# A change to a kernel

A Trainium2 kernel in raw Bass. Each change is traced through the code before it is run; then its result is given, and at the end why.

## The inputs

From the reference program:

~~~python
D_MODEL = 1024
BATCH = 1
SEQ = 512
DEPTH = 1
D_FF = 2816
D_PLE = 256
D_GMLP = D_MODEL
N_SGU_GROUPS = 4
CHUNK = 128
D_POOL = D_MODEL
POOL_WINDOWS = (2, 4, 8, 16)
N_POOL_GROUPS = len(POOL_WINDOWS)
D_IN = 2 * D_GMLP + D_POOL + 2 * D_MODEL
EPS = 1e-6
PLE_DIM = 256
D_MIX = D_MODEL
HEAD_DIM = 64
RMS_EPS = 1e-6
CONV_W = D_MIX // 4
CONV_K = 3
NSA_HEADS = 6
NSA_KV_HEADS = 2
NSA_GROUP = NSA_HEADS // NSA_KV_HEADS
NSA_W = NSA_HEADS * HEAD_DIM
NSA_KV_W = NSA_KV_HEADS * HEAD_DIM
CMP_BLOCK = 32
CMP_STRIDE = 16
SLC_BLOCK = 64
SLC_TOPK = 16
WIN = 512
Q_BLOCK = 128
FORCE_SCORE = 1e4
DIL_PAIRS = ((128, 1), (512, 4), (2048, 16))
DIL_HEADS_PER_PAIR = 2
DIL_HEADS = DIL_HEADS_PER_PAIR * len(DIL_PAIRS)
DIL_W = DIL_HEADS * HEAD_DIM
DIL_BLOCK = 128
IN_SIZES = ((CONV_W,) * 4
            + (NSA_W,) + (NSA_KV_W,) * 6
            + (NSA_HEADS * 3, NSA_W)
            + (DIL_W,) * 4)
D_IN_2 = sum(IN_SIZES)
_drawn_inputs = setup_inputs
def setup_inputs(seed=0):
    out = dict(first_inputs(seed))
    for name, value in second_inputs(seed + 1).items():
        if name != "x":
            out[name + "_2"] = value
    return out
def setup_inputs(seed=0):
    import zlib
    import numpy as np
    out = dict(_drawn_inputs(seed))
    spreads = {}
    factors = {'ffn1_pre_g': 4.346,
     'ffn1_post_g': 6.114,
     'mix_pre_g': 3.965,
     'sgu_norm_g': 23.774,
     'sgu_b': 8.0,
     'pool_scale': 6.094,
     'mix_post_g': 4.649,
     'ffn2_pre_g': 7.28,
     'ffn2_post_g': 8.0,
     'ple_pre_g': 8.0,
     'ple_post_g': 5.193,
     'norm_mix_2': 3.697,
     'conv_b_2': 34.098,
     'cmp_pe_2': 3.257,
     'p_2': 4.297,
     'w_ple_gate_2': 6.116,
     'w_ple_proj_2': 4.275}
    for name, (base, spread) in spreads.items():
        noise = np.random.default_rng([zlib.crc32(name.encode()), seed]).standard_normal(out[name].shape)
        drawn = base * np.exp(spread * noise) if base else spread * noise
        out[name] = __import__('jax').numpy.asarray(drawn.astype(out[name].dtype))
    for name, factor in factors.items():
        out[name] = (out[name] * factor).astype(out[name].dtype)
    return out
~~~

## The kernel

This version passes the check below. Parts that the changes do not touch are left out, as marked.

~~~python
from contextlib import ExitStack
import concourse.bass as bass
from concourse import mybir
F32 = mybir.dt.float32
F32R = mybir.dt.float32r
BF16 = mybir.dt.bfloat16
ALU = mybir.AluOpType
ACT = mybir.ActivationFunctionType
AX = mybir.AxisListType.X
T = 512
D = 1024
FF = 2816
KD = D // 128
NEG = -1.0e30
EPS = 1e-6
NRAW = 3
NSPLIT = 3
AHEAD = 2
COLS = [("ffn1_pre_g", 8), ("ffn1_post_g", 8), ("mix_pre_g", 8), ("sgu_norm_g", 8), ("pool_scale", 8),
        ("mix_post_g", 8), ("ffn2_pre_g", 8), ("ffn2_post_g", 8), ("ple_pre_g", 8), ("ple_post_g", 8),
        ("norm_mix_2", 8), ("norm_final_2", 8), ("conv_w_2", 6), ("conv_b_2", 2)]
class Queue:
    def __init__(self, sem):
        self.sem, self.count, self.items, self.met = sem, 0, [], {}
    def put(self, make, *after, inc=True):
        waits = []
        for tok in flat(after):
            key = tok[0].name
            if self.met.get(key, 0) < tok[1]:
                self.met[key] = tok[1]
                waits.append(tok)
        self.items.append((waits, make, self.sem if inc else None))
        if inc:
            self.count += 1
            return (self.sem, self.count)
        return None
    def run(self, eng):
        for waits, make, sem in self.items:
            for s, v in waits:
                eng.wait_ge(s, v)
            ins = make(eng)
            if sem is not None:
                ins.then_inc(sem, 1)
def flat(toks):
    for t in toks:
        if t is None:
            continue
        if isinstance(t, list):
            yield from flat(t)
        else:
            yield t
def now(*toks):
    last = {}
    for s, v in flat(toks):
        if s.name not in last or last[s.name][1] < v:
            last[s.name] = (s, v)
    return list(last.values())
class Ring:
    def __init__(self, aps):
        self.aps, self.free, self.at = aps, [[] for _ in aps], 0
    def take(self):
        i = self.at % len(self.aps)
        self.at += 1
        return i, self.aps[i], self.free[i]
class Operand:
    def __init__(self, hi, lo, first=0):
        self.hi, self.lo, self.first = hi, lo, first
        n = hi.shape[1]
        self.ready = [[] for _ in range(n)]
        self.early = [[] for _ in range(n)]
        self.war = [[] for _ in range(n)]
def two_blocks(nc, a, out):
    ctx = ExitStack()
    with ctx:
        def sem(name):
            return ctx.enter_context(nc.semaphore(name))
        base, top = 16512, 229344
        place = {"at": base}
        def at(name, shape, dt, offset):
            return nc.alloc_sbuf_tensor_at(name, shape, dt, offset=offset)
        def sb(name, shape, dt):
            n = 1
            for s in shape[1:]:
                n *= s
            n *= 2 if dt == BF16 else 4
            o = place["at"]
            place["at"] = o + (n + 31) // 32 * 32
            assert place["at"] <= top, (name, place["at"] - top)
            return at(name, shape, dt, o), o
# ... lines 90 to 96 left out
        f, f_o = sb("f", [128, KD, T], F32)
        raw, _ = sb("raw", [128, NRAW, 1024], F32)
        whi, _ = sb("whi", [128, NSPLIT, 1024], F32R)
        wlo, _ = sb("wlo", [128, NSPLIT, 1024], F32R)
# ... lines 101 to 158 left out
        G = [ctx.enter_context(nc.psum_tensor(f"G{i}", [128, T], F32)) for i in range(4)]
        X = [ctx.enter_context(nc.psum_tensor(f"X{i}", [128, T], F32)) for i in range(4)]
        gfree = [[] for _ in range(4)]
        xfree = [[] for _ in range(4)]
        pe, dve, sca, pool, sp = (Queue(sem(n)) for n in ("s_pe", "s_dve", "s_act", "s_pool", "s_sp"))
        raw_sem = [sem(f"s_raw{i}") for i in range(NRAW)]
        s_out = sem("s_out")
        n_sem = [0]
        def load(q, dst, src, *after):
            n_sem[0] += 1
            s = sem(f"s_ld{n_sem[0]}")
            q.put(lambda e: e.dma_start(dst, src).then_inc(s, 16), *after, inc=False)
            return (s, 16)
        def mm(o, lhs, rhs, start, stop, *after, inc=False):
            return pe.put(lambda e: e.matmul(o, lhs, rhs, start=start, stop=stop), *after, inc=inc)
        def tr(o, i, idn, *after, inc=False):
            return pe.put(lambda e: e.transpose(o, i, idn), *after, inc=inc)
        def act(o, i, fn, *after, **kw):
            return sca.put(lambda e: e.activation(o, i, fn, **kw), *after)
        def copy(q, o, i, *after):
            if q is sca:
                return act(o, i, ACT.Copy, *after)
            return q.put(lambda e: e.tensor_copy(o, i), *after)
        def tt(q, o, i0, i1, op, *after):
            return q.put(lambda e: e.tensor_tensor(o, i0, i1, op), *after)
        def stt(o, i0, s, i1, op0, op1, *after):
            return dve.put(lambda e: e.scalar_tensor_tensor(o, i0, s, i1, op0, op1), *after)
        def ts(q, o, i, s1, s2, op0, op1, *after):
            if s2 is None:
                return q.put(lambda e: e.tensor_scalar(o, i, s1, None, op0), *after)
            return q.put(lambda e: e.tensor_scalar(o, i, s1, s2, op0, op1), *after)
        def red(o, i, op, *after, **kw):
            return dve.put(lambda e: e.tensor_reduce(o, i, AX, op, **kw), *after)
        def rec(o, i, *after):
            return dve.put(lambda e: e.reciprocal(o, i), *after)
# ... lines 194 to 196 left out
        units = []
        split_done, pe_done = [], []
        sent = [0]
        raw_count = [0] * NRAW
        raw_tok = []
        def add_units(pieces_of, nk, wid):
            first = len(units)
            for k0 in range(0, nk, 2):
                units.append((pieces_of(k0, min(2, nk - k0)), min(2, nk - k0), wid))
            return (first, nk, wid)
        def plain(w, parts, row0=0):
            def pieces(k0, n):
                o, got = 0, []
                for c0, c1 in parts:
                    src = w[row0 + k0 * 128:row0 + (k0 + n) * 128, c0:c1].rearrange("(k p) c -> p k c", p=128)
                    got.append((0, 128, 0, n, o, c1 - c0, src))
                    o += c1 - c0
                return got
            return pieces
        def send(j):
            pieces, nk, wid = units[j]
            s = j % NRAW
            after = split_done[j - NRAW] if j >= NRAW else []
            v = raw[:, s, 0:nk * wid].rearrange("p (k c) -> p k c", k=nk)
            for p0, p1, k0, n, o, c, src in pieces:
                dst = v[p0:p1, k0:k0 + n, o:o + c] if o is not None else c(v[p0:p1, k0])
                sp.put(lambda e, dst=dst, src=src: e.dma_start(dst, src).then_inc(raw_sem[s], 16), after, inc=False)
                raw_count[s] += 16
            raw_tok.append((raw_sem[s], raw_count[s]))
        def split(j):
            pieces, nk, wid = units[j]
            n = nk * wid
            r, d = j % NRAW, j % NSPLIT
            used = pe_done[j - NSPLIT] if j >= NSPLIT else None
            hi = act(whi[:, d, 0:n], raw[:, r, 0:n], ACT.Copy, raw_tok[j], used)
            split_done.append([hi])
            lows.append((j, wlo[:, d, 0:n], raw[:, r, 0:n], whi[:, d, 0:n].bitcast(F32), [hi, raw_tok[j], used]))
        lows = []
        def low_parts():
            while lows:
                j, o, w, hi, after = lows.pop(0)
                split_done[j].append(tt(dve, o, w, hi, ALU.subtract, after))
        reach = [0]
        def ahead(n):
            low_parts()
            while len(split_done) <= min(n + reach[0], len(units) - 1):
                while sent[0] <= min(len(split_done) + NRAW - 1, len(units) - 1):
                    low_parts()
                    send(sent[0])
                    sent[0] += 1
                split(len(split_done))
        background = []
        def pump():
            while background:
                try:
                    next(background[0])
                    return
                except StopIteration:
                    background.pop(0)
        def drain_background():
            while background:
                pump()
        def gemm(group, x, tiles, by_token=False, order=None, pumps=(), hooks=None, ks=None):
            first, nk, wid = group
            done = [None] * tiles
            order = order or list(range(tiles))
            for u in range(0, nk, 2):
                n = first + u // 2
                ahead(n)
                if lows and lows[0][0] <= n:
                    low_parts()
                d = n % NSPLIT
                kn = min(2, nk - u)
                tok = None
                for ti, m in enumerate(order):
                    for kk in range(kn):
                        k = ks[u + kk] if ks else u + kk
                        wv = [w[:, d, kk * wid:(kk + 1) * wid] for w in (whi, wlo)]
                        xv = [v[:, x.first + k, :] for v in (x.hi, x.lo)]
                        for wi, xi in ((0, 0), (1, 0), (0, 1)):
                            if by_token:
                                o, lhs, rhs = G[m][:, 0:wid], xv[xi][:, m * 128:(m + 1) * 128], wv[wi]
                            else:
                                lhs = wv[wi][:, m * 128:(m + 1) * 128]
                                o, rhs = G[m][:, :], xv[xi]
                            s, e = u + kk == 0 and wi + xi == 0, u + kk == nk - 1 and xi == 1
                            inc = (kk == kn - 1 and xi == 1) and (u + kk == nk - 1 or ti == tiles - 1)
                            tok = mm(o, lhs, rhs, s, e, split_done[n], (x.ready if xi else x.early)[x.first + k],
                                     gfree[m] if s else None, inc=inc)
                            if e:
                                done[m] = tok
                    low_parts()
                    if ti in pumps:
                        pump()
                    if hooks and (u, ti) in hooks:
                        hooks[u, ti]()
                pe_done.append(tok)
            for k in range(nk):
                x.war[x.first + k] = [pe_done[-1]]
            return done
        at_bank = [0]
        def gemm_tile(n):
            b = at_bank[0] % 2
            at_bank[0] += 1
            ahead(n)
            d = n % NSPLIT
            for k in range(KD):
                for wi, xi in ((0, 0), (1, 0), (0, 1)):
                    w, x = (whi, wlo)[wi][:, d, k * 128:(k + 1) * 128], (XO.hi, XO.lo)[xi][:, k, :]
                    s, e = k == 0 and wi + xi == 0, k == KD - 1 and xi == 1
                    t = mm(G[b][:, :], w, x, s, e, split_done[n], (XO.ready if xi else XO.early)[k], gfree[b] if s else None, inc=e)
                if k % 2:
                    pump()
                if k == 3:
                    low_parts()
            pe_done.append(t)
            for k in range(KD):
                XO.war[k] = [t]
            return b, t
        def split_tile(i, t, tok, x, k):
            hi = act(x.hi[:, k, :], t, ACT.Copy, tok, x.war[k])
            lo = tt(dve, x.lo[:, k, :], t, x.hi[:, k, :].bitcast(F32), ALU.subtract, hi, x.war[k])
            x.early[k], x.ready[k] = [hi], [hi, lo]
            if i is not None:
                tmps.free[i] = [lo]
        XO, AO, BO = Operand(xh, xl), Operand(ah, al), Operand(bh, bl)
        PO = Operand(bh, bl, 4)
        A = a
        plan = {}
        def ffn_units(name, wg, wu, wd):
            for hf, (g0, g1) in enumerate(((0, 6), (6, 11))):
                for g in range(g0, g1):
                    c = g * 256
                    def pieces(k0, n, c=c):
                        return [(0, 128, 0, n, o, 256,
                                 w[k0 * 128:(k0 + n) * 128, c:c + 256].rearrange("(k p) c -> p k c", p=128))
                                for o, w in ((0, wg), (256, wu))]
                    plan[name, "gu", g] = add_units(pieces, KD, 512)
                for c in range(2):
                    plan[name, "dn", hf, c] = add_units(plain(wd, [(c * 512, c * 512 + 512)], g0 * 256),
                                                        2 * (g1 - g0), 512)
        def two(name, w, nk, c0=0):
            for c in range(2):
                plan[name, c] = add_units(plain(w, [(c0 + c * 512, c0 + c * 512 + 512)]), nk, 512)
        def inter(names):
            for c in range(2):
                for name, w, nk, c0 in names:
                    plan[name, c] = add_units(plain(w, [(c0 + c * 512, c0 + c * 512 + 512)]), nk, 512)
        ffn_units("ffn1", A["ffn1_w_gate"][0], A["ffn1_w_up"][0], A["ffn1_w_down"][0])
        win = A["w_in"][0]
        two("v", win, KD, D)
        two("u", win, KD, 0)
        two("c", win, KD, 2 * D)
        inter([("ga", win, KD, 3 * D), ("oa", A["w_out_a"][0], KD, 0)])
        inter([("gb", win, KD, 4 * D), ("ob", A["w_out_b"][0], KD, 0)])
        two("wo", A["w_o"][0], KD)
        ffn_units("ffn2", A["ffn2_w_gate"][0], A["ffn2_w_up"][0], A["ffn2_w_down"][0])
        for name, c in (("pp", 0), ("pg", 0), ("pg", 1), ("pp", 1)):
            w, nk = (A["ple_w_proj"][0], 2) if name == "pp" else (A["ple_w_gate"][0], KD)
            plan[name, c] = add_units(plain(w, [(c * 512, c * 512 + 512)]), nk, 512)
        w2 = A["w_in_2"][0]
        for name, parts in (("dq", [(2578, 2962)]), ("dk", [(2962, 3346)]), ("dv", [(3346, 3730)]),
                            ("vg", [(1792, 1920), (2048, 2194)])):
            plan[name] = add_units(plain(w2, parts), KD, sum(c1 - c0 for c0, c1 in parts))
        def column(*parts):
            o, got = 0, []
            for c0, c1 in parts:
                got.append((0, 128, 0, KD, o, c1 - c0, w2[:, c0:c1].rearrange("(k p) c -> p k c", p=128)))
                o += c1 - c0
            units.append((got, KD, 128))
            return len(units) - 1
        def pair_column(c0, r_):
            return column(*[(c0 + 192 * g + 64 * r_, c0 + 192 * g + 64 * r_ + 64) for g in range(2)])
        tiles_in = [(("q", r_), pair_column(1024, r_)) for r_ in range(3)]
        tiles_in += [(("kv", n), column((c, c + 128))) for n, c in enumerate((1408, 1536, 1664, 1920))]
        tiles_in += [(("nz", r_), pair_column(2194, r_)) for r_ in range(3)]
        tiles_in += [((n, m), column((c + 128 * m, c + 128 * m + 128))) for n, c in (("b", 0), ("c", 256))
                     for m in range(2)]
        tiles_in += [((n, m), column((c + 128 * m, c + 128 * m + 128))) for m in range(2)
                     for n, c in (("h", 512), ("z", 768))]
        tiles_in += [(("dz", m), column((3730 + 128 * m, 3858 + 128 * m))) for m in range(3)]
        wout2 = A["w_out_2"][0]
        out2_k = [0, 1, 2, 3, 5, 6, 7, 4]
        def wout_pieces(c0):
            def rows(p0, p1, k, r0):
                return (p0, p1, k, 1, 0, 512, wout2[r0:r0 + p1 - p0, c0:c0 + 512].rearrange("p (k c) -> p k c", k=1))
            def pieces(k0, n):
                got = []
                for i, k in enumerate(out2_k[k0:k0 + n]):
                    if 2 <= k < 5:
                        got += [rows(64 * g, 64 * g + 64, i, 256 + 192 * g + 64 * (k - 2)) for g in range(2)]
                    else:
                        got.append(rows(0, 128, i, k * 128))
                return got
            return pieces
        for c in range(2):
            plan["out2", c] = add_units(wout_pieces(c * 512), KD, 512)
        inter([("pg2", A["w_ple_gate_2"][0], KD, 0), ("pp2", A["w_ple_proj_2"][0], 2, 0)])
        xrow = f[:, :, :].rearrange("p k t -> p (k t)").rearrange("p (i c) -> p i c", i=4)
        grow = tmp_t[0:8, 3, 0:128]
        g_tok = load(sp, grow, A["ffn1_pre_g"][0].rearrange("(a c) -> a c", c=128))
        x_tok = []
        for n in range(4):
            x_tok.append(load(sp, xrow[:, :, n * 256:(n + 1) * 256],
                              A["x"][0].rearrange("(i p) c -> p i c", p=128)[:, :, n * 256:(n + 1) * 256]))
            if n < 3:
                send(n)
                sent[0] += 1
        colat, r = {}, 0
        for name, n in COLS:
            colat[name] = r
            r += n
        def col(name, m):
            return cols[:, colat[name] + m:colat[name] + m + 1]
        k1 = pool.put(lambda e: e.memset(ident[:, :], 0.0))
        k_id = pool.put(lambda e: e.affine_select(out=ident[:, :], in_=ident[:, :], compare_op=ALU.not_equal, fill=1.0,
                                                  base=0, pattern=[[-1, 128]], channel_multiplier=1), k1)
        k_ones = pool.put(lambda e: e.memset(ones[:, :], 1.0))
        k_eps = pool.put(lambda e: e.memset(eps[:, :], EPS))
        k_g = tr(X[2][:, 0:8], grow, ident[0:8, 0:8], g_tok, k_id, inc=True)
        k_cols = copy(dve, cols[:, 0:8], X[2][:, 0:8], k_g)
        xfree[2] = [k_cols]
        tmps.free[3] = [k_g]
        def lo(k):
            XO.ready[k] = [stt(XO.lo[:, k, :], h[:, k, :], col("ffn1_pre_g", k), XO.hi[:, k, :].bitcast(F32), ALU.mult,
                               ALU.subtract, XO.early[k])]
        h_tok = [None] * KD
        f_tok = [None] * KD
        def turn(k):
            b = k % 2
            for i in range(4):
                t = tr(X[b][:, i * 128:(i + 1) * 128], xrow[:, i, k * 128:(k + 1) * 128], ident[:, :],
                       x_tok[k // 2], k_id, xfree[b], inc=(i == 3))
            h_tok[k] = copy(dve, h[:, k, :], X[b][:, :], t)
            xfree[b] = [h_tok[k]]
            XO.early[k] = [act(XO.hi[:, k, :], h[:, k, :], ACT.Copy, h_tok[k], k_cols, scale=col("ffn1_pre_g", k))]
            f_tok[:] = [[t] for _ in range(KD)]
        for k in range(4):
            turn(k)
            if k:
                lo(k - 1)
            if k == 1:
                split(0)
            if k == 2:
                low_parts()
        lo(3)
        hs = [h[:, m, :] for m in range(KD)]
        fs = [f[:, m, :] for m in range(KD)]
        def sqrt_soon():
            act(lnr[:, 0:1], eps[:, 0:1], ACT.Sqrt, k_eps)
        class Sums:
            def __init__(self):
                self.first, self.acc, self.k_acc = True, None, None
            def gather(self, tile, tok):
                if self.acc is None:
                    self.ai, self.acc, fr = acts.take()
                    self.k_acc = act(self.acc, tile, ACT.Square, tok, fr)
                    return
                i, s, fr = sqs.take()
                k = act(s, tile, ACT.Square, tok, fr)
                self.k_acc = tt(pool, self.acc, self.acc, s, ALU.add, k, self.k_acc)
                sqs.free[i] = [self.k_acc]
            def gathered(self, last=False):
                acts.free[self.ai] = [self.total(self.acc, self.k_acc, last)]
            def add(self, tile, tok, last=False, ring=sqs):
                i, s, fr = ring.take()
                ring.free[i] = [self.total(s, act(s, tile, ACT.Square, tok, fr), last)]
            def total(self, s, k, last):
                for i in range(4):
                    self.t = mm(X[0][:, i:i + 1], s[:, i * 128:(i + 1) * 128], ones[:, 0:1], self.first and i == 0,
                                last and i == 3, k, k_ones, xfree[0] if self.first else None, inc=(i == 3))
                self.first = False
                return self.t
            def factor(self):
                k = act(rtok[:, :], X[0][:, 0:4], ACT.Sqrt, self.t, k_eps, rtok_free[0], bias=eps[:, 0:1],
                        scale=1.0 / D)
                xfree[0] = [k]
                self.rt = rec(rtok[:, :], rtok[:, :], k)
                rtok_free[0] = [self.rt]
            def diagonal(self):
                self.si, self.s, fr = sqs.take()
                self.dg = []
                for i in range(4):
                    o, r = self.s[:, i * 128:(i + 1) * 128], rtok[:, i:i + 1]
                    if i % 2:
                        self.dg.append(act(o, ident[:, :], ACT.Copy, self.rt, fr, scale=r))
                    else:
                        self.dg.append(ts(dve, o, ident[:, :], r, None, ALU.mult, None, self.rt, fr))
                rtok_free[0] = now(self.dg)
            def spread(self):
                for i in range(4):
                    t = mm(X[1][:, i * 128:(i + 1) * 128], ones[:, :], self.s[:, i * 128:(i + 1) * 128], True, True,
                           self.dg[i], xfree[1], inc=(i == 3))
                sqs.free[self.si] = [t]
                return t
        rtok_free = [None]
        class Stats(Sums):
            def tile(self, m):
                self.gather(hs[m], h_tok[m])
            def hooks(self):
                def last():
                    self.gathered(True)
                    self.factor()
                    self.diagonal()
                def end():
                    t = self.spread()
                    self.k = copy(dve, rpre[:, :], X[1][:, :], t)
                    xfree[1] = [self.k]
                return {(6, 0): last, (6, 2): end}
        def operand_hi(m, gain, tok):
            XO.early[m] = [act(XO.hi[:, m, :], hs[m], ACT.Copy, tok, k_cols, XO.war[m], scale=gain)]
        def operand_lo(m, gain):
            k = stt(XO.lo[:, m, :], hs[m], gain, XO.hi[:, m, :].bitcast(F32), ALU.mult, ALU.subtract, XO.early[m],
                    XO.war[m])
            XO.ready[m] = [k]
        class First(Stats):
            def pair(self, k):
                turn(k)
                split(len(split_done))
                turn(k + 1)
                lo(k)
                low_parts()
                lo(k + 1)
            def all(self):
                self.pair(6)
                reach[0] = AHEAD
                for m in range(KD):
                    self.tile(m)
            def hooks(self):
                return {(0, 0): lambda: self.pair(4), (2, 1): self.all, **Stats.hooks(self)}
        class Post(Sums):
            def __init__(self):
                Sums.__init__(self)
                self.toks = [None] * KD
                self.between = lambda: None
                self.k = None
            def tile(self, j, tok):
                self.toks[j] = tok
                if j < 4:
                    self.gather(fs[j], tok)
                else:
                    self.add(fs[j], tok, j == KD - 1, sqs if j < 6 else acts)
            def hooks(self):
                return {(6, 0): self.gathered}
            def factors(self):
                self.factor()
                self.diagonal()
            def along(self):
                self.k = self.spread()
            def end(self, gain, then):
                if self.k is None:
                    self.factors()
                    self.along()
                k = self.k
                st = Stats()
                for m in range(KD):
                    s = stt(fs[m], fs[m], gain(m), X[1][:, :], ALU.mult, ALU.mult, k, self.toks[m], k_half)
                    h_tok[m] = tt(dve, hs[m], hs[m], fs[m], ALU.add, s, h_tok[m])
                    f_tok[m] = [h_tok[m]]
                    operand_hi(m, col(then, m), h_tok[m])
                    st.tile(m)
                    if m == 0:
                        self.between()
                    if m:
                        operand_lo(m - 1, col(then, m - 1))
                    if m == 4:
                        ahead(len(split_done) - AHEAD)
                    if m == 5:
                        low_parts()
                operand_lo(KD - 1, col(then, KD - 1))
                xfree[1] = [s]
                return st
        def ffn(name, st, post_n, then, pumps=(), fill=None):
            hid = lambda i: (AO, i) if i < 8 else (BO, i - 8)
            toks = [None] * KD
            post = Post()
            for hf, (g0, g1) in enumerate(((0, 6), (6, 11))):
                for g in range(g0, g1):
                    done = gemm(plan[name, "gu", g], XO, 4, order=[0, 2, 1, 3], hooks=st.hooks() if g == 0 else None,
                                pumps=pumps if g else ())
                    made = []
                    for p in range(2):
                        si, s, fr = acts.take()
                        k = tt(dve, s, G[p][:, :], rpre[:, :], ALU.mult, st.k, done[p], fr)
                        gfree[p] = [k]
                        k1 = act(s, s, ACT.Silu, k)
                        i, t, fr = tmps.take()
                        k = tt(dve, t, G[2 + p][:, :], rpre[:, :], ALU.mult, done[2 + p], fr)
                        gfree[2 + p] = [k]
                        k = tt(pool, t, t, s, ALU.mult, k1, k)
                        acts.free[si] = [k]
                        made.append((i, t, k))
                    for p, (i, t, k) in enumerate(made):
                        split_tile(i, t, k, *hid(2 * (g - g0) + p))
                nk = 2 * (g1 - g0)
                both = Both(AO, BO, nk)
                for c in range(2):
                    done = gemm(plan[name, "dn", hf, c], both, 4, hooks=post.hooks() if hf and c else None)
                    if hf and c:
                        sqrt_soon()
                    def take(m, hf=hf, c=c, done=done):
                        j = 4 * c + m
                        if hf == 0:
                            toks[j] = act(fs[j], G[m][:, :], ACT.Copy, done[m], f_tok[j])
                        else:
                            toks[j] = tt(dve, fs[j], G[m][:, :], fs[j], ALU.add, done[m], toks[j])
                        gfree[m] = [toks[j]]
                        if hf:
                            post.tile(j, toks[j])
                    if fill and hf and c:
                        fill(take, post)
                    else:
                        for m in range(4):
                            take(m)
                both.close()
            return post.end(lambda m: half[:, 8 * post_n + m:8 * post_n + m + 1], then)
        class Both:
            def __init__(self, p, q, n):
                self.p, self.q, self.n, self.first = p, q, n, 0
                self.early, self.ready = p.early + q.early, p.ready + q.ready
                self.war = [None] * 16
                self.hi, self.lo = Pair(p.hi, q.hi), Pair(p.lo, q.lo)
            def close(self):
                for k in range(self.n):
                    (self.p if k < 8 else self.q).war[k % 8] = self.war[k]
        class Pair:
            def __init__(self, p, q):
                self.p, self.q = p, q
            def __getitem__(self, at):
                return self.p[at] if at[1] < 8 else self.q[:, at[1] - 8, :]
        k_idb = k_inv = k_mc = k_mb = k_md = k_cm = k_half = k_wst = sgb_t = pw_t = None
        def prepare():
            nonlocal k_idb, k_inv, k_mc, k_mb, k_md, k_cm, k_half, k_wst, sgb_t, pw_t, k_cols
            ti, rows, fr = tmps.take()
            g_toks = []
            for name, n in COLS:
                src = A[name][0].rearrange("k (a c) -> (k a) c", c=128) if name == "conv_w_2" else \
                    (A[name] if name == "norm_final_2" else A[name][0]).rearrange("(a c) -> a c", c=128)
                g_toks.append(load(sp, rows[colat[name]:colat[name] + n, 0:128], src, fr))
            ws_t = load(pool, wsr[:, :, :], A["sgu_w"][0].rearrange("g t s -> t g s"))
            sgb_t = load(pool, sgub[:, :, :].rearrange("p g t -> p (g t)"),
                         A["sgu_b"].rearrange("a g t -> a (g t)").partition_broadcast(128))
            pw_t = load(pool, poolw[:, :, :, :], A["pool_w"][0].rearrange("g (k p) d -> p g k d", p=128))
            for g in range(4):
                k_ws = pool.put(lambda e, g=g: e.affine_select(out=wsr[:, g, :], in_=wsr[:, g, :], pattern=[[-1, 128]],
                                                               channel_multiplier=1, compare_op=ALU.is_ge, fill=0.0,
                                                               base=0), ws_t)
            k_idb = copy(pool, identb[:, :], ident[:, :], k_id)
            for t in range(15):
                k_inv = pool.put(lambda e, t=t: e.memset(inv[:, t:t + 1], 1.0 / (t + 1)))
            yield
            yield
            yield
            k_g = tr(X[2][:, 0:104], rows[0:104, 0:128], ident[0:104, 0:104], g_toks, xfree[2], inc=True)
            k_cols = copy(dve, cols[:, :], X[2][:, 0:104], k_g)
            xfree[2] = [k_cols]
            tmps.free[ti] = [k_g]
            k_half = [ts(dve, half[:, 8 * n:8 * n + 8], cols[:, colat[w]:colat[w] + 8], 0.5, None, ALU.mult, None,
                         k_cols) for n, w in enumerate(("ffn1_post_g", "ffn2_post_g"))]
            yield
            for g in range(4):
                t = tr(X[2][:, g * 128:(g + 1) * 128], wsr[:, g, :], ident[:, :], k_ws, xfree[2], inc=(g == 3))
            k_wst = copy(dve, wst[:, :, :].rearrange("p g s -> p (g s)"), X[2][:, :], t)
            xfree[2] = [k_wst]
            yield
            zero = scr[:, 0, 0:128]
            k_z = pool.put(lambda e: e.memset(zero, 0.0))
            keep = dict(compare_op=ALU.is_ge, fill=NEG, base=0)
            k_mc = pool.put(lambda e: e.affine_select(out=mcaus[:, :], in_=zero, pattern=[[-1, 128]],
                                                      channel_multiplier=1, **keep), k_z)
            k_mb = pool.put(lambda e: e.affine_select(out=mband[:, 0, :], in_=zero, pattern=[[1, 128]],
                                                      channel_multiplier=-1, **keep), k_z)
            k_mb = copy(pool, mband[:, 1, :], mcaus[:, :], k_mc)
            zc = scr[:, 0, 0:124].rearrange("p (i n) -> p i n", i=4)
            k_cm = pool.put(lambda e: e.affine_select(out=mcmp[:, :, :], in_=zc, pattern=[[128, 4], [-16, 31]],
                                                      channel_multiplier=1, compare_op=ALU.is_ge, fill=NEG, base=-31), k_z)
            k_md = []
            for n, (d, md) in enumerate(((4, md4), (16, md16))):
                o = scr[0:d, 1, n * 128:n * 128 + 128].rearrange("p (a b) -> p a b", b=d)
                kz = pool.put(lambda e, o=o: e.memset(o, 0.0))
                ko = pool.put(lambda e, o=o, d=d: e.affine_select(out=o, in_=o, compare_op=ALU.not_equal, fill=1.0, base=0,
                                                                  pattern=[[0, 128 // d], [1, d]],
                                                                  channel_multiplier=-1), kz)
                oh = scr[0:d, 1, n * 128:n * 128 + 128]
                kp = mm(X[3][:, n * 128:n * 128 + 128], oh, oh, True, True, ko, inc=True)
                mt = scr[:, 0, 128 + n * 128:256 + n * 128]
                kd = ts(dve, mt, X[3][:, n * 128:n * 128 + 128], -1.0, -NEG, ALU.add, ALU.mult, kp)
                k0 = copy(pool, md[:, 0, :], mt, kd)
                k_md.append(pool.put(lambda e, md=md, mt=mt: e.affine_select(
                    out=md[:, 1, :], in_=mt, pattern=[[-1, 128]], channel_multiplier=1, **keep), kd))
                xfree[3] = [kd]
            for k in range(4):
                BO.war[k] = now(t, k_md, k_cm, kp)
            yield
        background.append(prepare())
        st = ffn("ffn1", First(), 0, "mix_pre_g", pumps=(3,))
        k_ln = [None] * 4
        v_tok = [[None, None] for _ in range(4)]
        for c in range(2):
            done = gemm(plan["v", c], XO, 4, by_token=True, hooks=st.hooks() if c == 0 else None)
            for i in range(4):
                v = vtok[:, i, c * 512:(c + 1) * 512]
                v_tok[i][c] = act(v, G[i][:, :], ACT.Gelu_apprx_tanh, done[i], f_tok, st.rt, scale=rtok[:, i:i + 1])
                gfree[i] = [v_tok[i][c]]
                k_bn = dve.put(lambda e, i=i, c=c, v=v: e.bn_stats(bnst[:, i, c, :], v), v_tok[i][c])
        rtok_free[0] = now(rtok_free, v_tok)
        for i in range(4):
            k_ag = dve.put(lambda e, i=i: e.bn_aggr(mv[:, i, :], bnst[:, i, :, :]), k_bn)
        k = act(lnr[:, :], mv[:, :, 1], ACT.Sqrt, k_ag, k_eps, bias=eps[:, 0:1])
        k_lr = rec(lnr[:, :], lnr[:, :], k)
        for i in range(4):
            k_ln[i] = ts(dve, vtok[:, i, :], vtok[:, i, :], mv[:, i, 0:1], lnr[:, i:i + 1], ALU.subtract, ALU.mult,
                         k_lr, v_tok[i])
        def sgu(j, si, u, k_u):
            b = 1 + j % 2
            for i in range(4):
                t = mm(X[b][:, i * 128:(i + 1) * 128], vtok[:, i, j * 128:(j + 1) * 128], wst[:, j // 2, :],
                       True, True, k_ln, k_wst, xfree[b], inc=(i == 3))
            ti, s, fr = tmps.take()
            bb = sgub[:, j // 2, :].unsqueeze(1).to_broadcast([128, 4, 128])
            k = stt(s.rearrange("p (i t) -> p i t", i=4), X[b][:, :].rearrange("p (i t) -> p i t", i=4),
                    col("sgu_norm_g", j), bb, ALU.mult, ALU.add, t, sgb_t, fr)
            xfree[b] = [k]
            k = tt(pool, s, s, u, ALU.mult, k, k_u)
            acts.free[si] = [k]
            split_tile(ti, s, k, AO, j)
            k_sgu[0] = t
            yield
# ... lines 725 to 753 left out
        def windows(c):
            for m in range(4):
                j = 4 * c + m
                gi = j // 2
                w = 2 << gi
                lo, src, k = 0, cpad[:, m, :], [k_c[m], k_csum[0]]
                for n in range(gi + 1):
                    dst, sh = csum[:, n % 2, :], 1 << n
                    lo += sh
                    k = [tt(pool, dst[:, lo:528], src[:, lo:528], src[:, lo - sh:528 - sh], ALU.add, k)]
                    src = dst
                yield
# ... lines 766 to 787 left out
        def gated(gname, oname, x, use, st, hooks=({}, {}), soon=False):
            for c in range(2):
# ... lines 790 to 812 left out
                for m in range(4):
# ... lines 814 to 817 left out
                    acts.free[si] = [k]
                while later:
                    later.pop(0)()
        later = []
        def use_a(j, ps, s, toks):
            y_tok[j] = tt(dve, fs[j], ps, s, ALU.mult, toks, k_cend, k_sgu)
            return y_tok[j]
        def use_b(j, ps, s, toks):
            ti, t, fr = tmps.take()
            k0 = tt(dve, t, ps, s, ALU.mult, toks, fr)
            k = tt(pool, t, t, fs[j], ALU.add, k0, y_tok[j])
            f_tok[j] = [k]
            tmps.free[ti] = None
            later.append(lambda: split_tile(ti, t, k, AO, j))
            return k0
# ... lines 833 to 835 left out
        for c in range(2):
# ... lines 837 to 839 left out
            for m in range(4):
# ... lines 841 to 843 left out
                post.tile(j, k)
        st = post.end(lambda m: col("mix_post_g", m), "ffn2_pre_g")
        def embed(k_p, *after):
            for k in range(2):
                for i in range(4):
                    t = tr(X[3][:, i * 128:(i + 1) * 128], prow[:, i, k * 128:(k + 1) * 128], ident[:, :],
                           k_p, xfree[3], inc=(i == 3))
                ti, s, fr = tmps.take()
                kc = copy(dve, s, X[3][:, :], t, fr)
                xfree[3] = [kc]
                PO.war[4 + k] = now(*after)
                split_tile(ti, s, kc, PO, 4 + k)
                yield
            BO.war[6] = BO.war[7] = [t]
# ... lines 858 to 861 left out
            def rest():
                take(2)
                take(3)
                post.factors()
# ... lines 866 to 868 left out
            def store_e():
                for m in range(4):
                    k_e[m] = act(emb[:, m, :], G[m][:, :], ACT.Copy, done[m])
                    gfree[m] = [k_e[m]]
# ... lines 873 to 875 left out
        def use_p(j, ps, s, tk):
            if ps is None:
                ps = emb[:, j, :]
            k = tt(dve, fs[j], ps, s, ALU.mult, tk, f_tok, k_e)
            post.tile(j, k)
            return k
# ... lines 882 to 885 left out
        def store(done, dst, *after, scale=None):
            got = []
            for m, d in enumerate(dst):
                got.append(stt(d, G[m][:, :], scale[m] if scale else 1.0, rpre[:, :], ALU.mult, ALU.mult, st.k, done[m],
                               *after))
                gfree[m] = [got[-1]]
            return got
# ... lines 893 to 906 left out
        def stats(n):
            o = n_stat[0]
            n_stat[0] += n
            assert o + n <= 256
            return stat[:, o:o + n]
        class Bank:
            def __init__(self, ap, free, i):
                self.ap, self.of, self.i = ap, free, i
            @property
            def free(self):
                return self.of[self.i]
            @free.setter
            def free(self, toks):
                self.of[self.i] = toks
# ... lines 921 to 924 left out
        def turn(name, banks):
            turns[name] += 1
            return banks[turns[name] % len(banks)]
        def qk(q, k, k0, i, masks, nm, den, *after):
            bank = turn("s", s_banks)
# ... lines 930 to 932 left out
            for mi, (o, mw, m) in enumerate(masks):
                t = mm(bank.ap[:, o:o + mw], identb[:, :], m, False, mi == len(masks) - 1,
                       k_idb, k_mc, k_mb, k_md, inc=(mi == len(masks) - 1))
            k1 = red(nm, bank.ap[:, 0:n], ALU.max, t, k_stat, negate=True)
            pi, p, fr = prbs.take()
# ... lines 938 to 940 left out
        def turn_p(pi, p, nb, k, q):
            bank = turn("t", t_banks)
            for b in range(nb):
                t = tr(bank.ap[:, b * 128:(b + 1) * 128], p[:, b * 128:(b + 1) * 128], ident[:, :], k, bank.free,
                       inc=(b == nb - 1))
            prbs.free[pi] = [t]
            ti, o, fr = ptrs.take()
            kc = copy(q, o[:, 0:nb * 128], bank.ap[:, 0:nb * 128], t, fr)
            bank.free = [kc]
            return ti, o, kc
        k_od = [None] * 4
        def dilated():
# ... lines 953 to 969 left out
            def combine(s):
                st = state[s]
                nM, r_ = st["s"][:, 0:1], st["s"][:, 1:2]
                k = red(nM, st["nm"], ALU.min, [p[3] for p in st["p"]])
                k = act(st["w"], st["nm"], ACT.Exp, k, bias=nM, scale=-1.0)
                k = tt(dve, st["dw"], st["den"], st["w"], ALU.mult, k)
                k = red(r_, st["dw"], ALU.add, k)
                k = rec(r_, r_, k)
                k = ts(dve, st["w"], st["w"], r_, None, ALU.mult, None, k)
                st["k"] = [ts(dve, p[1], p[1], st["w"][:, gi:gi + 1], None, ALU.mult, None, k)
                           for gi, p in enumerate(st["p"])]
            def weigh(n):
                i, j, gi = items[n]
                bank = o_banks[i % len(o_banks)]
                ti, o, kc = turned.pop(n)
                nb = state[n // 3]["p"][gi][2]
# ... lines 986 to 999 left out
            yield
            for n in range(len(items)):
                s, gi = n // 3, n % 3
                if gi == 2 and s + 1 < 8:
                    combine(s + 1)
                pi, p, nb, _ = state[s]["p"][gi]
                turned[n] = turn_p(pi, p, nb, state[s]["k"][gi], dve if n % 2 else sca)
                if n + 4 < len(items):
                    scores(n + 4)
                if n:
                    weigh(n - 1)
                yield
            weigh(len(items) - 1)
        def sigmoid(dst, src, *after):
            k = act(dst, src, ACT.Exp, *after, scale=-1.0)
            return rec(dst, dst, ts(dve, dst, dst, 1.0, None, ALU.add, None, k))
# ... lines 1016 to 1086 left out
            def finish():
                k1 = red(dn, pc, ALU.add, k)
                k1 = ts(dve, dn, dn, 1e-30, None, ALU.max, None, k1)
                k1 = rec(dn, dn, k1)
                gc = gates[:, :, :].rearrange("p i (n b) -> p (i n) b", b=3)[:, :, 0]
                k1 = tt(dve, dn, dn, gc, ALU.mult, k1, k_gt)
                k_pc[0] = [tt(dve, pc, pc, bc(dn), ALU.mult, k1), k_vc]
                for n in range(KD):
                    AO.war[n] = now(k_od, k_b2, k_pe, k_pc[0])
            k_pc.append(finish)
        def sparse():
# ... lines 1098 to 1101 left out
            def scores(n):
                r_, i, g, b = items[n]
                nm, den = stats(1), stats(1)
                sl = slice(64 * g, 64 * g + 64)
                state[n] = (den, *qk(qn[sl, r_, :], kvn[sl, 2 + b, :], 0, i, [(128 * i, 128, mcaus[:, :])], nm, den,
                                     k_q, k_kv))
            def scale(n):
                r_, i, g, b = items[n]
                den, pi, p, nb, k = state[n]
                c = (g * 3 + r_) * 3 + 1 + b
                k = rec(den, den, k)
                scaled[n] = ts(dve, p, p, den, gates[:, i, c:c + 1], ALU.mult, ALU.mult, k, k_gt)
            def coarse(n):
                r_, _, g, _ = items[n]
                bank = turn("t", t_banks)
                for i in range(4):
                    t = tr(bank.ap[0:31, i * 128:(i + 1) * 128], pcmp[:, i * 6 + g * 3 + r_, 0:31], ident[:, :],
                           k_pc[0], bank.free, inc=(i == 3))
                pct_tok[g] = copy(sca, sq_t[0:31, g, :], bank.ap[0:31, :], t, pct_free[g])
                bank.free = [pct_tok[g]]
# ... lines 1122 to 1151 left out
            yield
            for n in range(len(items)):
                if n + 1 < len(items):
                    scale(n + 1)
                if n + 2 < len(items) and items[n + 2][1] == 0 and items[n + 2][3] == 0:
                    coarse(n + 2)
                turned[n] = turn_p(*state.pop(n)[1:4], scaled.pop(n), dve if n % 2 else sca)
                if n + 3 < len(items):
                    scores(n + 3)
                if n:
                    weigh(n - 1)
                yield
            weigh(len(items) - 1)
            sqs.free = [pct_free[0], pct_free[1]]
        def attention():
            yield from dilated()
            yield from compress()
            yield from sparse()
# ... lines 1170 to 1181 left out
        def store_tile(n, dst, *after, scale=1.0):
            b, t = gemm_tile(n)
            gfree[b] = [stt(dst, G[b][:, :], scale, rpre[:, :], ALU.mult, ALU.mult, st.k, t, *after)]
            return gfree[b][0]
        for (name, m), n in tiles_in:
# ... lines 1187 to 1212 left out
            for last_tile, other, first in ((("z", 1), "h", 0), (("dz", 2), None, 5)):
# ... lines 1214 to 1223 left out
                elif other and (name, m) == ("dz", 0):
                    while later:
                        later.pop(0)()
        drain_background()
        while later:
            later.pop(0)()
        k_all = now(k_pc[0], AO.ready, list(kept[n, m] for n in "bch" for m in range(2)))
# ... lines 1231 to 1241 left out
        class Final(Sums):
            def __init__(self):
                Sums.__init__(self)
                self.gained = []
            def tile(self, j):
                if j < 4:
                    self.gather(hs[j], h_tok[j])
                else:
                    self.add(hs[j], h_tok[j], j == KD - 1, sqs if j < 6 else acts)
                self.gained.append(ts(dve, fs[j], hs[j], col("norm_final_2", j), None, ALU.mult,
                                      None, h_tok[j], k_att))
            def hooks(self):
                return {(6, 0): self.gathered}
        last = Final()
        def use_p2(j, ps, s, tk):
            ti, t, fr = tmps.take()
            k0 = tt(dve, t, ps, s, ALU.mult, tk, fr)
            h_tok[j] = tt(dve, hs[j], hs[j], t, ALU.add, k0, h_tok[j], XO.ready[j])
            tmps.free[ti] = [h_tok[j]]
            last.tile(j)
            return k0
# ... lines 1263 to 1282 left out
        def _(e):
            sp.run(e)
            e.wait_ge(s_out, 16 * KD)
        @block.gpsimd
        def _(e):
            pool.run(e)
        @block.vector
        def _(e):
            dve.run(e)
        @block.scalar
        def _(e):
            sca.run(e)
        @block.tensor
        def _(e):
            pe.run(e)
_INS = ["x", "p", "ffn1_pre_g", "ffn1_w_gate", "ffn1_w_up", "ffn1_w_down", "ffn1_post_g", "mix_pre_g", "w_in",
# ... lines 1299 to 1302 left out
_OUTS = [((1, 512, 1024), "float32")]
def kernel(**inputs):
# ... lines 1305 to 1310 left out
    for name in _INS:
        v = _np.ascontiguousarray(inputs[name])
        arrays[f"in_{name}_dram"] = v
        args[name] = nc.dram_tensor(f"in_{name}_dram", v.shape, _mybir.dt.from_np(v.dtype), kind="ExternalInput").ap()
    outs = []
    for i, (shape, dtype) in enumerate(_OUTS):
        dt = _mybir.dt.from_np(_np.dtype(dtype))
        outs.append(nc.dram_tensor(f"out_{i}_dram", shape, dt, kind="ExternalOutput").ap())
# ... lines 1319 to 1322 left out
~~~

## The check

Each version is built for the chip and then run in the instruction-level simulator with its race detector on. The run must end, and the outputs must be finite and agree with the reference within bounds. A version can fail by a data race, a semaphore race, a deadlock, NaN or inf, wrong values, a read of memory that it has not written, or a refusal by the build. The simulator fills memory that was never written with NaN and refuses most reads of bytes that still belong to an earlier tile. The race detector takes semaphore waits and drains, with what follows from them, as order. Queue order serves between TensorE's matmuls and transposes, except in the row-tile case below; on another engine it does not order a compute instruction's write after an earlier compute instruction's read, whatever the distance. It also counts as data races, when nothing orders them, two engines on one PSUM bank and 32-partition quadrant, reads included; two matmuls from different row tiles of one tiling mode into one bank and quadrant; and two Pool instructions in which different Q7 cores both read or both write the same 16 partitions, the cores being counted from each operand's start partition. A wait on an engine's compute instruction covers its earlier compute instructions. Most reads of SBUF or PSUM bytes last written under another tensor's name are refused, padding included.

## Change 1, to the kernel above

~~~diff
--- before.py
+++ after.py
@@ -422,6 +422,11 @@
                                ALU.subtract, XO.early[k])]
         h_tok = [None] * KD
         f_tok = [None] * KD
+        def refill():
+            low_parts()
+            while sent[0] < len(split_done) + NRAW:
+                send(sent[0])
+                sent[0] += 1
         def turn(k):
             b = k % 2
             for i in range(4):
@@ -435,11 +440,12 @@
             turn(k)
             if k:
                 lo(k - 1)
-            if k == 1:
-                split(0)
+            if k in (1, 3):
+                split(len(split_done))
             if k == 2:
-                low_parts()
+                refill()
         lo(3)
+        refill()
         hs = [h[:, m, :] for m in range(KD)]
         fs = [f[:, m, :] for m in range(KD)]
         def sqrt_soon():
@@ -512,16 +518,16 @@
         class First(Stats):
             def pair(self, k):
                 turn(k)
-                split(len(split_done))
                 turn(k + 1)
                 lo(k)
-                low_parts()
+                split(len(split_done))
                 lo(k + 1)
+                refill()
+                for m in range(k - 4, k) if k == 4 else range(4, KD):
+                    self.tile(m)
             def all(self):
                 self.pair(6)
                 reach[0] = AHEAD
-                for m in range(KD):
-                    self.tile(m)
             def hooks(self):
                 return {(0, 0): lambda: self.pair(4), (2, 1): self.all, **Stats.hooks(self)}
         class Post(Sums):
~~~

### Trace

1. The hunks in order.
 - Hunk 1 adds `refill()`: it runs `low_parts()`, then sends units until `sent[0]` equals `len(split_done) + NRAW`. It touches `raw`, `wlo`, `raw_sem` and the sync queue.
 - Hunk 2, the opening loop: a split now happens at k=1 and at k=3. `refill()` replaces `low_parts()` at k=2, and a second `refill()` follows `lo(3)`. It touches `whi`, `wlo` and `raw` slots 0 and 1.
 - Hunk 3, `First.pair`: the split moves behind `turn(k + 1)` and `lo(k)`. `refill()` replaces `low_parts()` and moves behind `lo(k + 1)`. The square sums of tiles 0..3 move into pair(4), and those of tiles 4..7 into pair(6).
 - The loop over tiles leaves `all`. The touched buffers are a slot of `acts`, the slots of `sqs`, `h`, and the Pool accumulate.

2. Opening loop by hand. The load loop has issued units 0, 1, 2, so `sent[0]` = 3 and `raw_tok` has three entries.
 - k=1: `split(0)` uses raw slot 0 and split slot 0, `used` is None, and `split_done` = [[hi0]].
 - k=2: `refill()` first runs `low_parts()`, so `split_done[0]` = [hi0, lo0]. Then 3 < 1+3 gives `send(3)`, whose `after` is `split_done[0]`, and `sent[0]` = 4.
 - k=3: `split(1)`. After `lo(3)`, `refill()` appends lo1, and 4 < 5 gives `send(4)` behind [hi1, lo1]; `sent[0]` = 5.

3. Can the DMA of unit 3 overwrite raw slot 0 while it is still being read? Its readers are ScalarE's hi0 and VectorE's lo0. `put` flattens the list at call time, and `low_parts()` has already run, so both tokens become waits on the sync queue. The same holds for units 4, 5 and 6, since `refill` always empties `lows` before its first send. The overwrite is ordered.

4. Can the increments of unit 3 satisfy a wait meant for unit 0? Unit 0 has two pieces, so `raw_tok[0]` is (raw_sem[0], 32), and unit 3 raises the count to 64. Send(3) waits for hi0 and lo0, both of which stand behind the wait for 32. A new increment therefore cannot arrive before the old wait is over. The two DMAs of one unit share a semaphore, but the wait asks for their full sum, which agrees with the Trainium skill's DMA page: only the full count means that all data landed.

5. First gemm, u=0: `ahead(0)` finds `lows` empty and `len(split_done)` = 2, which is not <= 0, so nothing is split. The matmuls wait on [hi0, lo0]. After ti=0, the hook (0,0) runs pair(4).
 - `turn(4)` uses X[0] behind `xfree[0]` = h_tok[2]; `turn(5)` uses X[1] behind h_tok[3].
 - `lo(4)` follows, then `split(2)` with raw slot 2, split slot 2 and `used` None, then `lo(5)`.
 - `refill()` completes `split_done[2]`, and 5 < 6 gives `send(5)` behind it.
 - Tiles 0..3 are gathered.

6. u=2: `ahead(1)` does nothing, as 3 <= 1 is false. `split_done[1]` holds both tokens, and operand slices 2 and 3 have `early` and `ready` from the opening loop. After ti=1, pair(6) runs `split(3)`: raw slot 0, split slot 0, `used` = `pe_done[0]`. Does that entry exist? `pe_done.append(tok)` ran at the end of u=0, so its length is 1. The last matmul of u=0 has `inc` true, so the token is real. Closed.

7. Does the reuse of split slot 0 wait for every reader of `whi` and `wlo`? The matmuls of unit 0 are covered by `pe_done[0]`, because the Trainium skill's TensorE page states that matmuls complete in program order. VectorE's lo0 also read `whi` slot 0, and those matmuls waited for lo0, so it follows transitively. The new lo3 carries `used` too.

8. Rest of the group. Pair(6)'s `refill()` gives 6 < 7, `send(6)`, so `sent[0]` = 7, and then `reach[0]` = 2.
 - u=4: `ahead(2)`: 4 <= 4, sent 7 <= 6 is false, `split(4)` with `raw_tok[4]` present and `pe_done[1]` present.
 - u=6: `ahead(3)`: 5 <= 5, sent 7 <= 7, `low_parts()`, `send(7)` behind `split_done[4]`, `split(5)` with `pe_done[2]`.
 - Unit 4 onward keeps `sent` = splits + 3, the relation the loop in `ahead` itself maintains. No index runs ahead of its list.

9. Could a cycle of waits arise? ScalarE's `split(3)` waits for TensorE's u=0, which stands ahead of pair(6)'s transposes and needs only unit 0, `XO` slices 0 and 1, and the transposes of tiles 4 and 5. VectorE's copies for those transposes are queued before anything that depends on `split(3)`. The sync queue blocks in send(6) until hi3 and lo3; no later load on that queue feeds them, since unit 3 was queued earlier. There is no cycle.

10. Early squares. `gather(hs[m], h_tok[m])` for m=0..3 waits on copies already made. The first takes an `acts` slot as the accumulator, and the others take `sqs` slots, freed by the Pool add. Each add waits for its square and for the previous `k_acc`. Does anyone take those rings between pair(4) and pair(6)? The printed path makes no take in that interval: `ffn` takes `acts` after the gemm, and `diagonal` takes `sqs` at (6,0). The background is not pumped at g=0 because `pumps if g else ()`. The accumulator is released by `gathered` at (6,0), after all eight tiles. The lines placing these rings are left out, so their addresses cannot be checked.

11. `for m in range(k - 4, k) if k == 4 else range(4, KD)` parses as one conditional iterable: 0..3, then 4..7. Every tile is counted once.

12. VectorE order in pair: copy 4, copy 5, lo4, lo5, low part 2. ScalarE order: hi4, hi5, split hi2, squares. Each low part names its hi token, and `lo(k)` waits `XO.early[k]`. The later rewrite of `cols` in `prepare` waits for `k_g` on TensorE, which stands behind matmuls that needed `XO.ready[7]`; no reader of the gain column is left open. X[0] passes to the sums through `xfree[0]` = h_tok[6] at (6,0), as TensorE writes over a finished VectorE read.

13. Weighing: no fault was found. The riskiest new access is send(3), issued already at k=2, onto raw slot 0; `low_parts()` at the head of `refill` closes it by completing `split_done[0]`. Next comes `split(3)` onto slot 0, closed by `pe_done[0]`. The values computed are unchanged, so the forecast is a pass.

Verdict before the run: it passes the check (chance of passing: 91 in 100).

### Result

The version passed the check.

## Why change 1 passed

A near version failed with a data race:

~~~text
RaceCondition: Single-core race (core 0)
READ(raw_57) without proper synchronization with prior op WRITE(raw_57) that updates s_raw0 to 48, but this READ only waited on s_raw0 >= 32. The prior op is SDMA packets on HWDGE queue of SP (qSPDynamicHW) engines 0,1,2,3,4,5,6,7,8,9,10,11,12,13,14,15 (#11 on engine 0).
Prior Instruction I-130 :  SP DMACopy wait:S[s_act]>=3 out=[dt.float32@raw_57_set:[[3072, 128], [512, 2], [1, 256]]] in=[dt.float32@in_ffn1_w_gate_dram_set+2162688:[[2816, 128], [360448, 2], [1, 256]]] queue=qSPDynamicHW mode=Copy oob_is_err=True cce_op=AluOpType.bypass single_packet=False ant_dge_precooked=True  update:S[s_raw0]+=16
[cut]
~~~

From that version to this one:

~~~diff
--- before.py
+++ after.py
@@ -423,8 +423,9 @@
         h_tok = [None] * KD
         f_tok = [None] * KD
-        def split_send():
-            split(len(split_done))
-            send(sent[0])
-            sent[0] += 1
+        def refill():
+            low_parts()
+            while sent[0] < len(split_done) + NRAW:
+                send(sent[0])
+                sent[0] += 1
         def turn(k):
             b = k % 2
@@ -441,9 +442,9 @@
                 lo(k - 1)
             if k in (1, 3):
-                split_send()
+                split(len(split_done))
             if k == 2:
-                low_parts()
+                refill()
         lo(3)
-        low_parts()
+        refill()
         hs = [h[:, m, :] for m in range(KD)]
         fs = [f[:, m, :] for m in range(KD)]
@@ -520,7 +521,7 @@
                 turn(k + 1)
                 lo(k)
-                split_send()
+                split(len(split_done))
                 lo(k + 1)
-                low_parts()
+                refill()
                 for m in range(k - 4, k) if k == 4 else range(4, KD):
                     self.tile(m)
~~~

Raw slot 0 is where this change could break most easily. `send(3)` moves up into the opening loop, while unit 0 still has two readers of that slot: the ScalarE copy in `split(0)` and the VectorE subtract queued by `low_parts()`.

The DMA's only guard is `after = split_done[j - NRAW]`, flattened at the moment of `put`. `split` leaves just `[hi]` there; `low_parts()` appends the subtract. `refill` calls `low_parts()` before its loop, so `send(3)` waits for both.

The near version called `split(len(split_done))` and `send(sent[0])` back to back. At k=1 the list was [hi0]: two operand copies plus the split make the printed `s_act` >= 3, with no VectorE wait. The input offset 2162688 is 768 * 2816, the gate piece of unit 3, which takes `s_raw0` from 32 to 48. The READ is likely unit 0's subtract, queued only at k=2 and waiting for 32; the message does not name its instruction.

`split_send` in `pair` left unit 5 the same gap behind unit 2 (not run, since the race at unit 3 stopped that run).

The rule comes from the message: the read and the new write need a semaphore order. The earlier kernel was protected because `ahead` ran `low_parts()` before each `send`.

On a chip. No chip run of this version is shown, and a pass in the simulator leaves that open.

The trace in hindsight. Step 3 decided it: `low_parts()` has run when `put` flattens the list, so both readers of slot 0 become waits. Step 4's 32 and 64 agree with the message, whose 48 is the first of unit 3's two pieces.

Step 8 is false in "Unit 4 onward keeps `sent` = splits + 3": after `split(4)` there are seven sent and five splits. The surplus is three only just before each split; the per-step numbers given there are right, and no list is overrun.

Step 10 rested on left-out lines for where the `acts` and `sqs` slots lie. The pass settles that doubt for the simulator only.

To carry over. When a refill DMA is issued earlier, check that its wait list already names every reader of the old buffer at the moment the list is read, above all a reader whose instruction is queued later by a deferred helper.
